# A change to a kernel

A Trainium2 kernel in Tile. Each change is traced through the code before it is run; then its result is given, and at the end why.

## The inputs

From the reference program:

~~~python
D_MODEL = 1024
BATCH = 1
SEQ = 256
DEPTH = 2
HEAD_DIM = 64
MIX_WIDTH = D_MODEL
GROUP_WIDTH = MIX_WIDTH // 2
N_HEADS = GROUP_WIDTH // HEAD_DIM
CONV_WIDTH = 31
MOBA_BLOCK = 256
MOBA_TOPK = 3
MOBA_Q_CHUNK = 32
NSA_KV_HEADS = 2
NSA_KV_WIDTH = NSA_KV_HEADS * HEAD_DIM
NSA_CMP_LEN = 32
NSA_CMP_STRIDE = 16
NSA_CMP_HIDDEN = 256
NSA_SEL_BLOCK = 64
NSA_TOPN = 16
NSA_WINDOW = 512
NSA_Q_CHUNK = 64
NSA_FORCE = 1e4
SWA_KV_HEADS = 2
SWA_KV_WIDTH = SWA_KV_HEADS * HEAD_DIM
SWA_WINDOW = 128
BAND_Q_BLOCK = 128
EPS = 1e-6
NEG = -1e30
TINY = 1e-30
EVEN_SIZES = (GROUP_WIDTH, GROUP_WIDTH, GROUP_WIDTH, GROUP_WIDTH, GROUP_WIDTH, GROUP_WIDTH, GROUP_WIDTH)
ODD_SIZES = (GROUP_WIDTH, NSA_KV_WIDTH, NSA_KV_WIDTH, NSA_KV_WIDTH, NSA_KV_WIDTH, NSA_KV_WIDTH,
             NSA_KV_WIDTH, 3 * N_HEADS, GROUP_WIDTH, GROUP_WIDTH, SWA_KV_WIDTH, SWA_KV_WIDTH, GROUP_WIDTH)
EVEN_IN = sum(EVEN_SIZES)
ODD_IN = sum(ODD_SIZES)
CHUNK = 64
MIX_WIDTH_2 = D_MODEL
D_FF = 2816
def setup_inputs(seed=0):
    out = dict(first_inputs(seed))
    for name, value in second_inputs(seed + 1).items():
        if name != "x":
            out[name + "_2"] = value
    return out
def setup_inputs(seed=0):
    import zlib
    import numpy as np
    out = dict(_drawn_inputs(seed))
    spreads = {}
    factors = {'norm_g': 2.797,
     'a_conv_b': 2.84,
     'a_ln_g': 5.279,
     'a_ln_b': 6.472,
     'b_qnorm_g': 8.0,
     'b_knorm_g': 8.0,
     'c_qnorm_g': 8.0,
     'c_knorm_cmp_g': 43.163,
     'c_knorm_slc_g': 8.0,
     'c_knorm_win_g': 8.0,
     'c_pos_k': 8.0,
     'c_pos_v': 43.056,
     'c_k_b1': 8.0,
     'c_k_b2': 35.782,
     'c_v_b1': 42.148,
     'c_v_b2': 25.993,
     'd_qnorm_g': 8.0,
     'd_knorm_g': 8.0,
     'd_sinks': 47.624,
     'a0_2': 20.44,
     'k_k_2': 200.0,
     'ln_x_b_2': 200.0,
     'ffn1_norm_2': 7.391,
     'mix_norm_2': 2.989,
     'w_lora_up_2': 8.0,
     'a_lora_up_2': 4.396,
     'k_a_2': 8.0,
     'r_k_2': 3.867,
     'ln_x_w_2': 45.834,
     'ffn2_norm_2': 7.537}
    for name, (base, spread) in spreads.items():
        noise = np.random.default_rng([zlib.crc32(name.encode()), seed]).standard_normal(out[name].shape)
        drawn = base * np.exp(spread * noise) if base else spread * noise
        out[name] = jnp.asarray(drawn.astype(out[name].dtype))
    for name, factor in factors.items():
        out[name] = (out[name] * factor).astype(out[name].dtype)
    return out
~~~

## The kernel

This version passes the check below. Parts that the changes do not touch are left out, as marked.

~~~python
import math
from contextlib import ExitStack
import numpy as np
import concourse.bass as bass
import concourse.tile as tile
from concourse import mybir
F32 = mybir.dt.float32
F32R = mybir.dt.float32r
I32 = mybir.dt.int32
AF = mybir.ActivationFunctionType
OP = mybir.AluOpType
AX = mybir.AxisListType
D = 1024
S = 256
# ... lines 15 to 26 left out
class Banks:
    def __init__(self, pool):
        self.pool = pool
    def using(self, **tags):
        self.tags, self.turn = tags, dict.fromkeys(tags, 0)
        return self
    def tile(self, shape, dtype, tag, name):
        banks = self.tags[tag]
        i = banks[self.turn[tag] % len(banks)]
        self.turn[tag] += 1
        return self.pool.tile(shape, dtype, tag=f"bank{i}", name=name)
class Net:
    def __init__(self, ctx, tc, plan, wstream, x, vec, vcols, ident):
# ... lines 40 to 49 left out
        self.keep = ctx.enter_context(tc.tile_pool(name="keep", bufs=1))
        self.ring = ctx.enter_context(tc.tile_pool(name="ring", bufs=1))
        self.banks = Banks(ctx.enter_context(tc.tile_pool(name="banks", bufs=1, space=bass.MemoryType.PSUM)))
# ... lines 53 to 56 left out
        self.vec = self.keep.tile([128, vec.shape[1]], F32, name="vec")
        nc.sync.dma_start(xs[0], x[:, 0:2])
        nc.scalar.dma_start(self.gain0, vec[:, vcols["norm0"]:vcols["norm0"] + KT])
        self.vcols = vcols
        self.ones = self.keep.tile([128, 128], F32, name="ones")
        nc.gpsimd.memset(self.ones, 1.0)
        self.ident = self.keep.tile([128, 128], F32, name="ident")
# ... lines 64 to 74 left out
    def v(self, name, j=0):
        c = self.vcols[name] + j
        return self.vec[:, c:c + 1]
# ... lines 78 to 102 left out
    def mm3(self, out, ah, al, bh, bl, start, stop):
        mm = self.nc.tensor.matmul
        mm(out, ah, bh, start=start, stop=False, skip_group_check=True)
        mm(out, ah, bl, start=False, stop=False, skip_group_check=True)
        mm(out, al, bh, start=False, stop=stop, skip_group_check=True)
    def split(self, pool, src, tag, bufs=1):
        nc = self.nc
        hi = pool.tile(list(src.shape), F32R, tag=tag + "h", name=tag + "h", bufs=bufs)
        lo = pool.tile(list(src.shape), F32R, tag=tag + "l", name=tag + "l", bufs=bufs)
        nc.scalar.copy(hi, src)
        nc.vector.tensor_tensor(lo, src, hi.bitcast(F32), op=OP.subtract)
        return hi, lo
    def scaled(self, gain):
        nc, ring = self.nc, self.ring
        self.h = []
        for k in range(KT):
            x = self.x[k]
            hi = ring.tile([128, S], F32R, tag=f"hh{k}", name=f"hh{k}")
            lo = ring.tile([128, S], F32R, tag=f"hl{k}", name=f"hl{k}")
            g = self.gain0[:, k:k + 1] if gain == "norm0" else self.v(gain, k)
            nc.scalar.activation(hi, x, AF.Copy, scale=g)
            nc.vector.scalar_tensor_tensor(lo, x, g, hi.bitcast(F32), op0=OP.mult, op1=OP.subtract)
            self.h.append((hi, lo))
    def squares(self):
        nc, ring = self.nc, self.ring
# ... lines 128 to 143 stand in the diff
            v.tensor_tensor(t, y, y, op=OP.mult)
            v.scalar_tensor_tensor(t, t, -0.5, a, op0=OP.mult, op1=OP.mult)
            v.scalar_tensor_tensor(y, t, 1.5, y, op0=OP.add, op1=OP.mult)
        return y
    def spread(self, psum, src, tag="ss"):
        ps = psum.tile([128, S], F32, tag=tag, name="spread")
        for tt in range(2):
            self.nc.tensor.transpose(ps[:, tt * 128:tt * 128 + 128], src(tt), self.ident)
        return ps
    def rms_sum(self, psum):
        ps = psum.tile([128, 2], F32, tag="ss", name="ss")
        for tt in range(2):
# ... lines 156 to 158 left out
        self.rstok = self.rsqrt(ps, [128, 2], 1.0 / D, 1e-6, "m")
    def rms_spread(self, psum):
        nc, ring = self.nc, self.ring
        ps = self.spread(psum, lambda tt: self.rstok[:, tt:tt + 1].to_broadcast([128, 128]))
        rs = ring.tile([128, 2, S], F32, tag="rs", name="rs")
        nc.vector.tensor_copy(rs[:, 1], ps)
        nc.scalar.activation(rs[:, 0], ps, AF.Copy, scale=0.5)
        self.rs, self.rs2 = rs[:, 1], rs
        self.rsh, self.rsb = (rs[:, i:i + 1].to_broadcast([128, 2, S]) for i in range(2))
# ... lines 168 to 170 left out
    def ffn(self, tag, gain):
        nc, tc = self.nc, self.tc
        with ExitStack() as c:
# ... lines 174 to 177 left out
            mid = {}
# ... lines 179 to 187 left out
            def gate_up(m):
# ... lines 189 to 193 left out
                self.feature_tiles(ps, (tag, "gu", m), first=m == 0,
                                   mid=(lambda: self.rms_spread(psum)) if m == 2 else None)
# ... lines 196 to 212 left out
    def feature_tiles(self, ps, key, first=False, mid=None):
        mm = self.nc.tensor.matmul
# ... lines 215 to 227 left out
    def proj_t(self, psum, key, ptag="mm", first=False, mid=None):
        ps = psum.tile([128, 2, S], F32, tag=ptag, name="mm")
        self.feature_tiles(ps, key, first, mid)
        return ps
    def lead(self, psum, keys, tags, first=True):
# ... lines 233 to 237 left out
    def proj_n(self, psum, key, mid=None):
        n = self.offs[(*key, 0)][1] * 2 // KT
        ps = psum.tile([128, 2, 256], F32, tag="mm", name="mm")
        mm = self.nc.tensor.matmul
        for tt in range(2):
# ... lines 243 to 254 left out
        ps = [psum.tile([128, n], F32, tag=tag, name="mm") for _ in range(2)]
        mm = self.nc.tensor.matmul
# ... lines 257 to 265 left out
    def ysplit(self, src_fn, k):
        nc, ring = self.nc, self.ring
        hi = ring.tile([128, S], F32R, tag=f"hh{k}", name=f"yh{k}")
        lo = ring.tile([128, S], F32R, tag=f"hl{k}", name=f"yl{k}")
        src = src_fn
        nc.scalar.copy(hi, src)
        nc.vector.tensor_tensor(lo, src, hi.bitcast(F32), op=OP.subtract)
        self.y[k] = (hi, lo)
# ... lines 274 to 277 left out
                ps = psum.tile([128, 2, S], F32, tag=tags[p], name="mm")
# ... lines 279 to 285 left out
    def attend(self, psum, work, q, kT, vN, rq, dist, slopes, pv, first, last, gate=None, sink=None, split=False):
        nc, ident = self.nc, self.ident
# ... lines 288 to 325 left out
        t1 = psum.tile([128, 2, 128], F32, tag="t1", name="t1")
# ... lines 327 to 358 left out
                t = work.tile([128, 2, S], F32, tag="uv", name="uv", bufs=2)
# ... lines 360 to 376 left out
                own = psum.tile([128, S], F32, tag="t1", name="own")
# ... lines 378 to 402 left out
            kn = work.tile([128, 2, 512], F32, name="kn")
# ... lines 404 to 413 left out
            kq = work.tile([128, 2, 512], F32, name="kq")
            nc.scalar.activation(kq, kn, AF.Square)
            rk = work.tile([128, 16], F32, name="rk")
# ... lines 417 to 427 left out
                q2 = work.tile([128, 2, S], F32, tag="uv", name="q2", bufs=2)
# ... lines 429 to 431 left out
                qs = psum.tile([128, 2, 2, 2], F32, tag="ss", name="qs")
# ... lines 433 to 463 left out
                ps = psum.tile([128, S], F32, tag="ss", name="mu")
                for j in range(4):
                    nc.tensor.matmul(ps, ones, cv[:, j], start=(j == 0), stop=(j == 3))
                mu = work.tile([128, S], F32, name="mu")
# ... lines 468 to 471 left out
                ps = psum.tile([128, 2], F32, tag="ss", name="va")
# ... lines 473 to 508 left out
        c0 = self.vcols["pos_" + name]
# ... lines 510 to 518 left out
        ps = psum.tile([128, 256], F32, tag="mm", name="hid")
# ... lines 520 to 528 left out
        ps = psum.tile([128, 2, 30], F32, tag="ss", name="hid")
# ... lines 530 to 537 left out
    def odd(self, tag, gain, cst):
        nc, tc = self.nc, self.tc
        with ExitStack() as c:
# ... lines 541 to 564 left out
            kn = work.tile([128, 2, 6, 64], F32, name="kn")
# ... lines 566 to 577 left out
            kq = work.tile([128, 12, 64], F32, name="kq")
            nc.scalar.activation(kq, k3, AF.Square)
            rk = work.tile([128, 12], F32, name="rk")
            nc.vector.tensor_reduce(rk, kq, op=OP.add, axis=AX.X)
            rk = self.rsqrt(rk, [128, 12], 1.0 / 64, 1e-6, "k")
# ... lines 583 to 587 left out
                ps = psum.tile([128, S], F32, tag="t1", name="tk")
# ... lines 589 to 602 left out
                    qs = psum.tile([128, 2, 2, 2], F32, tag="ss", name="qs")
# ... lines 604 to 613 left out
            def gate(i, t):
                g = work.tile([128, 2, 2], F32, tag="gate", name="gate", bufs=4)
# ... lines 616 to 619 left out
            def unit(t, q, rq, a, pv, first, last, **kw):
                self.attend(psum, work, q[:, t], kT[:, a],
# ... lines 622 to 624 left out
                            pv, first, last, split=True, **kw)
            qd, _, rsd = queries("d")
# ... lines 627 to 631 left out
            ps = psum.tile([128, 15], F32, tag="ss", name="kc")
# ... lines 633 to 640 left out
            ps = psum.tile([128, 15], F32, tag="ss", name="kc")
# ... lines 642 to 654 left out
            ps = psum.tile([128, 64], F32, tag="ss", name="vc")
# ... lines 656 to 689 left out
            ps = psum.tile([128, S], F32, tag="t1", name="tc")
            for tt in range(2):
                nc.tensor.transpose(ps[:120, tt * 128:tt * 128 + 128], pc[:, tt].rearrange("p h c -> p (h c)"), ident)
            nc.scalar.copy(pcT[:120], ps[:120])
            for t in range(4):
                pv = psum.tile([128, S], F32, tag="pv", name="pv")
                unit(t, qc, rsc, 0, pv, True, False, gate=gate(1, t))
                unit(t, qc, rsc, 1, pv, False, False, gate=gate(2, t))
                nc.tensor.matmul(pv, vbd[:120, t].rearrange("p e d -> p (e d)"), pcT[:120], start=False, stop=True,
                                 skip_group_check=True)
                nc.scalar.copy(yb[:, t], pv)
# ... lines 701 to 709 left out
            for k in (4, 5, 6, 7, 0, 1, 2, 3):
                nc.vector.tensor_tensor(yb[:, k], yb[:, k], z[:, k], op=OP.mult)
                self.ysplit(yb[:, k], k)
            self.out_half(psum, tag, 1, ("mm", "s"))
            self.out_half(psum, tag, 0, ("mm", "s"))
    def mix(self, tag, l, cst):
        nc, tc, ident = self.nc, self.tc, self.ident
        e2, blk = cst["e2"], cst["blk64"]
# ... lines 718 to 724 stand in the diff
            half = work.tile([128, 8], F32, name="half")
# ... lines 726 to 740 stand in the diff
            shifted(led[0], wag, 12)
# ... lines 742 to 751 stand in the diff
                    j = 2 * b + u
                    w = slice(j * 128, j * 128 + 128)
                    nc.tensor.matmul(pw[:, u], lora[0:64, w], wag[0:64, 0], start=True, stop=True)
                    nc.tensor.matmul(pa[:, u], lora[64:128, w], wag[64:128, 0], start=True, stop=True)
                for u in range(2):
                    j = 2 * b + u
                    nc.scalar.activation(sw[:, u], pw[:, u], AF.Tanh, bias=half[:, j:j + 1], scale=0.5)
# ... lines 759 to 874 stand in the diff
                        nc.vector.tensor_tensor(x, ps, x, op=OP.add)
                        nc.vector.transpose(flat(xT), flat(x))
# ... lines 877 to 978 stand in the diff
    def retention(self, tag, l, psum, work, cst, units):
        nc = self.nc
        qk = {}
        qs = {}
        def project(name):
            ps = self.proj_t(psum, (tag, name))
            q = qs[name] = work.tile([128, 2, S], F32, tag="pd", name="rx", bufs=2)
            nc.vector.tensor_tensor(q, ps, self.rsb, op=OP.mult)
        def rotate(name):
            q = qs[name]
            ps = psum.tile([128, 2, S], F32, tag="mm", name="rot")
            for u in range(2):
                nc.tensor.matmul(ps[:, u], cst["rot"], q[:, u], start=True, stop=True)
            b = lambda m: m[:, None, :].to_broadcast([128, 2, S])
            o = qk[name] = work.tile([128, 2, S], F32, tag={"rq": "pr", "rk": "pk"}[name], name=name)
            nc.vector.tensor_tensor(o, ps, b(cst["sin"]), op=OP.mult)
            nc.vector.tensor_tensor(q, q, b(cst["cos"]), op=OP.mult)
            nc.vector.tensor_tensor(o, o, q, op=OP.add)
# ... lines 997 to 1003 stand in the diff
                rotate("rk")
# ... lines 1005 to 1019 stand in the diff
            p, j = slice(64 * (h % 2), 64 * (h % 2) + 64), h // 2
            q, k = qk["rq"][p, j], qk["rk"][p, j]
            ps = psum.tile([128, 384], F32, tag="mm", name="rs")
            nc.tensor.matmul(ps[:, 0:256], k[:, 0:128], q, start=True, stop=True)
            nc.tensor.matmul(ps[:, 256:384], k[:, 128:256], q[:, 128:256], start=True, stop=True)
            s = work.tile([128, 384], F32, tag="pz", name="rsc", bufs=2)
            nc.vector.tensor_tensor(s[:, 0:256], ps[:, 0:256], cst["dec"][:, h], op=OP.mult)
            nc.vector.tensor_tensor(s[:, 256:384], ps[:, 256:384], cst["dec"][:, h, 0:128], op=OP.mult)
            return s
        def values(h, s):
            ps = psum.tile([128, S], F32, tag="mm", name="ro")
            w = slice(h * 128, h * 128 + 128)
# ... lines 1032 to 1038 stand in the diff
            for tt in range(2):
                nc.tensor.matmul(ps2[:, tt, h:h + 1], oq[:, tt * 128:tt * 128 + 128], self.ones[:, 0:1], start=True,
                                 stop=True)
        s = [scores(0), scores(1)]
        sq = []
        for h in range(4):
            sq.append(values(h, s[h]))
            if h < 2:
                s.append(scores(h + 2))
# ... lines 1048 to 1050 left out
        rn = self.rsqrt(ps2, [128, 2, 4], 1.0 / 128, 1e-6, "q")
        for h in range(4):
            sp = self.spread(psum, lambda tt: rn[:, tt, h:h + 1].to_broadcast([128, 128]))
            nc.vector.tensor_tensor(o[h], o[h], sp, op=OP.mult)
            nc.vector.tensor_tensor(o[h], o[h], g[:, h], op=OP.mult)
            self.ysplit(o[h], 4 + h)
    def final(self, gain, out):
        nc = self.nc
        psum = self.banks.using(sum=(0,), ss=(1,))
        o = [self.ring.tile([128, 4, S], F32, tag="raw", name="o", bufs=RAW) for _ in range(2)]
        ps = psum.tile([128, 2], F32, tag="sum", name="sum")
        for k in range(KT):
            t = self.ring.tile([128, S], F32, tag=f"hl{k}", name="t")
# ... lines 1064 to 1083 left out
def _out(add, tag, w, order=(0, 1)):
    for half in order:
# ... lines 1086 to 1099 left out
def layout(a):
    stream = []
    def add(key, w, parts=None):
# ... lines 1103 to 1105 left out
    cols, at = [], {}
    def col(name, rows):
        at[name] = sum(c.shape[0] for c in cols)
        cols.append(rows)
    w = a["e_w_in"][0]
    uv, ug, za, q, k, v, zb = (w[:, i * 512:i * 512 + 512] for i in range(7))
# ... lines 1112 to 1119 left out
    for b in (2, 3, 0, 1):
        zz = za if b < 2 else zb
# ... lines 1122 to 1132 left out
    qc, kc, vc, ks, vs, kw, vw, gc, zc, qd, kd, vd, zd = np.split(w, np.cumsum(sizes)[:-1], axis=1)
# ... lines 1134 to 1138 left out
    def heads(name, m):
# ... lines 1140 to 1161 left out
    w2 = np.stack([a["c_k_w2"][0].reshape(2, 128, 64), a["c_v_w2"][0].reshape(2, 128, 64)])
    loras = []
    for i in range(2):
# ... lines 1165 to 1169 left out
        lora = np.concatenate([np.concatenate([g("w_lora_up"), g("a_lora_up")]), g("g_lora_up")], 1)
# ... lines 1171 to 1184 left out
        for name, src in (("na", "ffn1_norm"), ("mix", "mix_norm"), ("nb", "ffn2_norm"), ("mu", "shift_mu"),
                          ("w0", "w0"), ("a0", "a0"), ("kk", "k_k"), ("ka", "k_a"), ("rk", "r_k"),
                          ("lw", "ln_x_w"), ("lb", "ln_x_b")):
# ... lines 1188 to 1204 left out
    t1, t0 = p[:, None] + 128, p[:, None]
# ... lines 1206 to 1208 left out
    pairs = [2.0 ** -(4 * e + t + 1) for t in range(4) for e in range(2)]
# ... lines 1210 to 1220 left out
    lev = [(s // 2 == t // 2) & (s < t)]
# ... lines 1222 to 1226 left out
    half = p % 64 // 32
    c["rot"] = np.zeros((128, 128), f)
    c["rot"][np.where(half == 0, p + 32, p - 32), p] = np.where(half == 0, f(-1), f(1))
    inv = (f(1.0) / np.power(f(10000.0), np.linspace(0.0, 1.0, 32, dtype=f))).astype(f)
# ... lines 1231 to 1239 left out
def network(tc, plan, vcols, ap):
    with ExitStack() as c:
# ... lines 1242 to 1251 left out
        with tc.tile_pool(name="early", bufs=1) as early:
# ... lines 1253 to 1256 left out
        late = c.enter_context(tc.tile_pool(name="late", bufs=1))
        constants(late, MIX_CONST, FOR_MIX)
        for l in range(2):
            cst["lora"] = late.tile([128, 1024], F32, tag="lora", name="lora")
# ... lines 1261 to 1274 left out
    vcols = lay.pop("at")
# ... lines 1276 to 1286 left out
~~~

## The check

Each version is built for the chip and then run in the instruction-level simulator with its race detector on. The run must end, and the outputs must be finite and agree with the reference within bounds. A version can fail by a data race, a semaphore race, a deadlock, NaN or inf, wrong values, a read of memory that it has not written, or a refusal by the build. The simulator fills memory that was never written with NaN and refuses most reads of bytes that still belong to an earlier tile. Tile gives a tile its slot at its first write; tiles of one tag take their slots in the order in which the code first writes them, while other ready work may be reordered; a deadlock over slots is found when the kernel is built.

## Change 1, to the kernel above

~~~diff
--- before.py
+++ after.py
@@ -128,16 +128,19 @@
         self.sq = sq = ring.tile([128, 2, S], F32, tag="sqa", name="sqa")
         nc.scalar.activation(sq, self.xs[0], AF.Square)
         for i in range(1, 4):
-            t = ring.tile([128, 2, S], F32, tag="sqt", name="sqt", bufs=2)
+            t = ring.tile([128, 2, S], F32, tag="sqt", name="sqt", bufs=1)
             nc.scalar.activation(t, self.xs[i], AF.Square)
             nc.vector.tensor_tensor(sq, sq, t, op=OP.add)
-    def rsqrt(self, src, shape, scale, eps, name):
+    def rsqrt(self, src, shape, scale, eps, name, floor=None):
         nc = self.nc
         full = {"k": [128, 16], "q": [128, 2, 4], "m": [128, 2]}[name]
         a, y, t = (self.ring.tile(full, F32, tag=i + name, name=i, bufs=2)[..., :shape[-1]]
                    for i in ("ra", "ry", "rt"))
         v = nc.vector
-        v.tensor_scalar(a, src, scale, eps, op0=OP.mult, op1=OP.add)
+        if floor is None:
+            v.tensor_scalar(a, src, scale, eps, op0=OP.mult, op1=OP.add)
+        else:
+            v.tensor_scalar(a, src, floor, None, op0=OP.max)
         v.tensor_scalar(y.bitcast(I32), a.bitcast(I32), 1, None, op0=OP.logical_shift_right)
         v.tensor_scalar(y.bitcast(I32), y.bitcast(I32), -1.0, float(0x5f3759df), op0=OP.mult, op1=OP.add)
         for _ in range(3):
@@ -718,7 +721,7 @@
         C = 64
         DK = -math.exp(-0.5)
         with ExitStack() as c:
-            psum = self.banks.using(mm=(0, 1), ch=(2, 4), ss=(3,), inv=(5, 6), y=(7,))
+            psum = self.banks.using(mm=(0, 1), ch=(2, 4), ss=(3,), inv=(5, 6), y=(7, 3))
             work = c.enter_context(tc.tile_pool(name="mw", bufs=1))
             gm, lev, eye, scan, rot, cos, sin, dec = (cst[n] for n in MIX_CONST)
             lora = cst["lora"]
@@ -726,15 +729,20 @@
             for i, name in enumerate(("w0", "a0")):
                 c0 = self.vcols[f"{name}{l}"]
                 nc.gpsimd.tensor_scalar(half[:, 4 * i:4 * i + 4], self.vec[:, c0:c0 + 4], 0.5, None, op0=OP.mult)
+            rest = work.tile([128, 18], F32, name="rest")
+            for i, n, name in ((0, 14, "mu"), (14, 4, "ka")):
+                c0 = self.vcols[f"{name}{l}"]
+                nc.gpsimd.tensor_scalar(rest[:, i:i + n], self.vec[:, c0:c0 + n], -1.0, 1.0, op0=OP.mult, op1=OP.add)
             self.scaled(f"mix{l}")
+            heads = [slice(0, 64), slice(64, 128)]
             def shifted(ps, out, mu):
                 pz = work.tile([128, 2, S + 1], F32, tag="pz", name="pz", bufs=2)
                 nc.gpsimd.memset(pz[:, :, 0:1], 0.0)
                 nc.vector.tensor_tensor(pz[:, :, 1:], ps, self.rsb, op=OP.mult)
                 d = work.tile([128, 2, S], F32, tag="pd", name="pd", bufs=2)
-                nc.vector.tensor_tensor(d, pz[:, :, 0:S], pz[:, :, 1:], op=OP.subtract)
-                for u in range(2):
-                    nc.vector.scalar_tensor_tensor(out[:, u], d[:, u], self.v(f"mu{l}", mu + u), pz[:, u, 1:],
+                for u in range(2):
+                    nc.scalar.activation(d[:, u], pz[:, u, 0:S], AF.Copy, scale=self.v(f"mu{l}", mu + u))
+                    nc.vector.scalar_tensor_tensor(out[:, u], pz[:, u, 1:], rest[:, mu + u:mu + u + 1], d[:, u],
                                                    op0=OP.mult, op1=OP.add)
             led = self.lead(psum, [(tag, "wag"), (tag, "k", 0), (tag, "r", 0)], ("mm", "ch", "mm"))
             wag = work.tile([128, 2, S], F32, name="wag")
@@ -742,10 +750,9 @@
             nc.scalar.activation(wag[0:64, 0], wag[0:64, 0], AF.Tanh)
             nc.scalar.activation(wag[:, 1], wag[:, 1], AF.Tanh, scale=0.5)
             nc.scalar.activation(wag[:, 1], wag[:, 1], AF.Copy, scale=0.5, bias=0.5)
-            loras = {}
-            def lora_pair(b, ptag):
-                sw = work.tile([128, 2, S], F32, tag="sw", name="sw")
-                av = work.tile([128, 2, S], F32, tag="av", name="av")
+            def lora_pair(q, b, ptag):
+                sw = work.tile([128, 2, S], F32, tag="sw", name="sw", bufs=2)
+                av = work.tile([128, 2, S], F32, tag="av", name="av", bufs=2)
                 pw = psum.tile([128, 2, S], F32, tag=ptag, name="pw")
                 pa = psum.tile([128, 2, S], F32, tag=ptag, name="pa")
                 for u in range(2):
@@ -759,116 +766,128 @@
                     nc.scalar.activation(av[:, u], pa[:, u], AF.Tanh, bias=half[:, 4 + j:5 + j], scale=0.5)
                 for t in (sw, av):
                     nc.scalar.activation(t, t, AF.Copy, scale=0.5, bias=0.5)
-                loras[2 * b], loras[2 * b + 1] = (sw[:, 0], av[:, 0]), (sw[:, 1], av[:, 1])
+                q.update(sw=sw, av=av)
             def spread2(rn, tag):
-                wide = work.tile([128, 2, 2, 64], F32, tag="wide", name="wide", bufs=2)
-                nc.vector.tensor_copy(wide, rn[:, :, :, None].to_broadcast([128, 2, 2, 64]))
-                return self.spread(psum, lambda tt: wide[:, tt].rearrange("p e d -> p (e d)"), tag)
-            def w4(name, bufs):
-                return work.tile([128, 4, 128], F32, tag=name, name=name, bufs=bufs)
-            def w2(name, bufs):
-                return work.tile([128, 4, 64], F32, tag=name, name=name, bufs=bufs)
-            def operands(q, j, k, r, v):
-                s_, a = loras[j]
-                c4 = lambda t: t.rearrange("p (c t) -> p c t", t=C)
-                ls = work.tile([128, S], F32, tag="ls", name="ls", bufs=2)
-                nc.vector.tensor_tensor_scan(ls, scan, s_, 0.0, op0=OP.mult, op1=OP.add)
-                e1 = work.tile([128, 4, C + 1], F32, tag="e1", name="e1", bufs=2)
+                wide = work.tile([128, 2, 4, 64], F32, tag="pd", name="wide", bufs=2)
+                nc.scalar.copy(wide, rn[:, :, :, None].to_broadcast([128, 2, 4, 64]))
+                ps = psum.tile([128, 2, S], F32, tag=tag, name="spread")
+                for u in range(2):
+                    for tt in range(2):
+                        nc.tensor.transpose(ps[:, u, tt * 128:tt * 128 + 128],
+                                            wide[:, tt, 2 * u:2 * u + 2].rearrange("p e d -> p (e d)"), ident)
+                return ps
+            def by_head(src, tag):
+                ps = psum.tile([128, 2, 2, 2], F32, tag=tag, name="sums")
+                for u in range(2):
+                    for tt in range(2):
+                        nc.tensor.matmul(ps[:, tt, u], src[:, u, tt * 128:tt * 128 + 128], e2, start=True, stop=True)
+                return ps.rearrange("p t u e -> p t (u e)")
+            def two(tag, n, bufs=1):
+                t = work.tile([128, 2, 2, S], F32, tag=tag, name=n, bufs=bufs)
+                return t[:, 0], t[:, 1]
+            def w8(name, n, bufs=2):
+                return work.tile([128, 8, n], F32, tag=name, name=name, bufs=bufs)
+            c8 = lambda t: t.rearrange("p u (c t) -> p (u c) t", t=C)
+            flat = lambda m: m.rearrange("p n t -> p (n t)")
+            def operands(q, b):
+                k, r, v, s_, a = (q[n] for n in ("k", "r", "v", "sw", "av"))
+                ls, em = two("op1", "lsem")
+                kk, kq = two("op2", "kkq")
+                for u in range(2):
+                    nc.vector.tensor_tensor_scan(ls[:, u], scan, s_[:, u], 0.0, op0=OP.mult, op1=OP.add)
+                e1 = work.tile([128, 8, C + 1], F32, tag="e1", name="e1")
                 nc.gpsimd.memset(e1[:, :, 0:1], 1.0)
-                nc.scalar.activation(e1[:, :, 1:], c4(ls), AF.Exp, scale=DK)
-                ec = work.tile([128, 4], F32, tag="ec", name="ec", bufs=4)
-                nc.scalar.copy(ec, e1[:, :, C])
-                em = work.tile([128, S], F32, tag="em", name="em", bufs=2)
+                nc.scalar.activation(e1[:, :, 1:], c8(ls), AF.Exp, scale=DK)
+                ec = work.tile([128, 2, 4], F32, tag="ec", name="ec", bufs=2)
+                nc.scalar.copy(ec, e1[:, :, C].rearrange("p (u c) -> p u c", u=2))
                 nc.scalar.activation(em, ls, AF.Exp, scale=-DK)
-                kk = work.tile([128, S], F32, tag="kk", name="kk", bufs=2)
-                nc.vector.tensor_scalar(kk, k, self.v(f"kk{l}", j), None, op0=OP.mult)
-                kq = work.tile([128, S], F32, tag="kq", name="kq", bufs=2)
+                for u in range(2):
+                    nc.scalar.activation(kk[:, u], k[:, u], AF.Copy, scale=self.v(f"kk{l}", 2 * b + u))
                 nc.scalar.activation(kq, kk, AF.Square)
                 yield
-                ps = psum.tile([128, 2, 2], F32, tag="inv", name="kn")
-                for tt in range(2):
-                    nc.tensor.matmul(ps[:, tt], kq[:, tt * 128:tt * 128 + 128], e2, start=True, stop=True)
-                rn = work.tile([128, 2, 2], F32, tag="rn", name="rn", bufs=2)
-                nc.vector.tensor_scalar(rn, ps, 1e-24, None, op0=OP.max)
-                rn = self.rsqrt(rn, [128, 2, 2], 1.0, 0.0, "q")
+                rn = self.rsqrt(by_head(kq, "inv"), [128, 2, 4], 1.0, 0.0, "q", floor=1e-24)
+                kh = work.tile([128, 2, S], F32, tag="kh", name="kh")
+                for u in range(2):
+                    nc.scalar.activation(kh[:, u], a[:, u], AF.Identity, scale=self.v(f"ka{l}", 2 * b + u),
+                                         bias=rest[:, 14 + 2 * b + u:15 + 2 * b + u])
+                nc.vector.tensor_tensor(kh, kh, k, op=OP.mult)
+                for u in range(2):
+                    nc.vector.scalar_tensor_tensor(kq[:, u], r[:, u], self.v(f"rk{l}", 2 * b + u), kh[:, u],
+                                                   op0=OP.mult, op1=OP.mult)
                 yield
                 sp = spread2(rn, "inv")
                 nc.vector.tensor_tensor(kk, kk, sp, op=OP.mult)
-                kh = work.tile([128, S], F32, tag="kh", name="kh", bufs=2)
-                nc.vector.tensor_scalar(kh, a, -1.0, self.v(f"ka{l}", j), op0=OP.add, op1=OP.mult)
-                nc.vector.scalar_tensor_tensor(kh, kh, 1.0, k, op0=OP.add, op1=OP.mult)
-                nc.vector.scalar_tensor_tensor(kq, r, self.v(f"rk{l}", j), kh, op0=OP.mult, op1=OP.mult)
-                yield
-                ps = psum.tile([128, S], F32, tag="inv", name="bonus")
+                ps = psum.tile([128, 2, S], F32, tag="inv", name="bonus")
                 nc.tensor.matmul(ps, blk, kq, start=True, stop=True)
-                bonus = work.tile([128, S], F32, tag="bonus", name="bonus", bufs=4)
-                nc.vector.tensor_tensor(bonus, ps, v[:, 0:S], op=OP.mult)
-                nc.scalar.activation(bonus, bonus, AF.Identity, bias=self.v(f"lb{l}", j))
-                ar, bk, bh = w4("ar", 4), w4("bk", 2), w4("bh", 2)
-                nc.vector.scalar_tensor_tensor(ar[:, :, 0:64], c4(kk), -1.0, e1[:, :, 0:C], op0=OP.mult, op1=OP.mult)
-                nc.vector.tensor_tensor(ar[:, :, 64:128], c4(r), e1[:, :, 1:], op=OP.mult)
+                ar, bk = w8("ar", 128), w8("bk", 128)
+                nc.vector.scalar_tensor_tensor(ar[:, :, 0:64], c8(kk), -1.0, e1[:, :, 0:C], op0=OP.mult, op1=OP.mult)
                 nc.vector.tensor_tensor(a, kk, a, op=OP.mult)
-                for e in range(2):
-                    p = slice(64 * e, 64 * e + 64)
-                    bs, ks = slice(64 * e, 64 * e + 64), slice(64 - 64 * e, 128 - 64 * e)
-                    nc.vector.tensor_tensor(bk[p, :, bs], c4(a)[p], c4(em)[p], op=OP.mult)
-                    nc.vector.tensor_tensor(bk[p, :, ks], c4(kh)[p], c4(em)[p], op=OP.mult)
-                nc.vector.tensor_tensor(bh, bk, ec[:, :, None].to_broadcast([128, 4, 128]), op=OP.mult)
-                q.update(ec=ec, bonus=bonus, ar=ar, bk=bk, bh=bh, v=v)
-            def chunks(q, j):
-                ar, bk, bh, v = (q[n] for n in ("ar", "bk", "bh", "v"))
-                gr = []
-                for e in range(2):
-                    p = slice(64 * e, 64 * e + 64)
+                nc.vector.tensor_tensor(bk[:, :, 0:64], c8(a), c8(em), op=OP.mult)
+                nc.vector.tensor_tensor(bk[:, :, 64:128], c8(kh), c8(em), op=OP.mult)
+                nc.vector.tensor_tensor(ar[:, :, 64:128], c8(r), e1[:, :, 1:], op=OP.mult)
+                bonus = work.tile([128, 2, S], F32, tag="bonus", name="bonus", bufs=2)
+                nc.vector.tensor_tensor(bonus, ps, v, op=OP.mult)
+                for u in range(2):
+                    nc.scalar.activation(bonus[:, u], bonus[:, u], AF.Identity, bias=self.v(f"lb{l}", 2 * b + u))
+                q.update(ec=ec, bonus=bonus, ar=ar, bk=bk)
+            def pairs(name, lhs, rhs, tag="inv"):
+                ps = psum.tile([128, 8, 64], F32, tag=tag, name=name)
+                for n in range(8):
+                    for e, p in enumerate(heads):
+                        nc.tensor.matmul(ps[p, n], lhs(e, p, n), rhs(e, p, n), start=True, stop=True)
+                return ps
+            def chunks(q, b):
+                ar, bk, v = (q[n] for n in ("ar", "bk", "v"))
+                gb, gk = w8("gb", 128), w8("gk", 128)
+                for u in range(2):
                     yield
-                    ps = psum.tile([128, 4, 128], F32, tag="inv", name="gram")
+                    m = slice(4 * u, 4 * u + 4)
+                    pb = psum.tile([128, 4, 128], F32, tag="inv", name="gram")
+                    pk = psum.tile([128, 4, 128], F32, tag="inv", name="gram")
                     for n in range(4):
-                        nc.tensor.matmul(ps[:, n], bk[p, n], ar[p, n], start=True, stop=True)
-                    g = w4(f"gr{e}", 2)
-                    nc.vector.tensor_tensor(g, ps, gm[:, None, :].to_broadcast([128, 4, 128]), op=OP.mult)
-                    gr.append(g)
-                uv = w4("uv", 2)
-                yield
-                ps = psum.tile([128, 4, 128], F32, tag="inv", name="vt")
-                for n in range(4):
-                    nc.tensor.transpose(ps[:, n], v[:, 64 * n:64 * n + 128], ident)
-                nc.scalar.copy(uv[0:64, :, 64:128], ps[0:64, :, 64:128])
-                nc.scalar.copy(uv[64:128, 1:4, 0:64], ps[64:128, 0:3, 0:64])
-                nc.scalar.copy(uv[64:128, 0, 0:64], ps[64:128, 3, 0:64])
-                nbk = w4("nbk", 2)
-                yield
-                ps = psum.tile([128, 4, 128], F32, tag="inv", name="bt")
-                for n in range(4):
-                    nc.tensor.transpose(ps[:, n], bh[:, n], ident)
-                nc.scalar.copy(nbk, ps)
-                z0 = w2("z0", 2)
-                yield
-                ps = psum.tile([128, 4, 64], F32, tag="inv", name="z0")
-                for n in range(4):
+                        for e, p in enumerate(heads):
+                            nc.tensor.matmul(pb[p, n], bk[p, 4 * u + n, 0:64], ar[p, 4 * u + n], start=True, stop=True)
+                        for e, p in enumerate(heads):
+                            nc.tensor.matmul(pk[heads[1 - e], n], bk[p, 4 * u + n, 64:128], ar[p, 4 * u + n],
+                                             start=True, stop=True)
+                    for g, ps in ((gb, pb), (gk, pk)):
+                        nc.vector.tensor_tensor(g[:, m], ps, gm[:, None, :].to_broadcast([128, 4, 128]), op=OP.mult)
+                b8 = lambda m: m[:, None, :].to_broadcast([128, 8, 64])
+                x, xT = w8("x", 64, 1), w8("xT", 64)
+                nc.vector.tensor_tensor(xT, gb[:, :, 0:64], b8(lev[:, 0]), op=OP.mult)
+                nc.vector.tensor_tensor(xT, xT, b8(eye), op=OP.add)
+                nc.vector.transpose(flat(x), flat(xT))
+                vt = work.tile([128, 2, 4, 64], F32, tag="vt", name="vt", bufs=2)
+                nbk = work.tile([128, 8, 2, 64], F32, tag="nbk", name="nbk", bufs=2)
+                def values():
+                    ps = psum.tile([128, 2, 2, 128], F32, tag="inv", name="vt")
+                    for u in range(2):
+                        for i in range(2):
+                            nc.tensor.transpose(ps[:, u, i], v[:, u, 128 * i:128 * i + 128], ident)
+                    for i, p in enumerate(heads):
+                        for e in range(2):
+                            nc.scalar.copy(vt[heads[1 - e], :, i::2], ps[p, :, :, heads[e]])
+                def updates(u):
+                    m = slice(4 * u, 4 * u + 4)
+                    ps = psum.tile([128, 4, 128], F32, tag="inv", name="bt")
+                    for n in range(4):
+                        nc.tensor.transpose(ps[:, n], bk[:, 4 * u + n], ident)
+                    nc.scalar.copy(nbk[:, m, 0], ps[:, :, 0:64])
                     for e in range(2):
-                        p, o = slice(64 * e, 64 * e + 64), slice(64 - 64 * e, 128 - 64 * e)
-                        nc.tensor.matmul(ps[p, n], gr[e][o, n, 0:64], uv[o, n, p], start=True, stop=True)
-                nc.scalar.copy(z0, ps)
-                x, xT, t1 = w2("x", 2), w2("xT", 2), w2("t1", 2)
-                b4 = lambda m: m[:, None, :].to_broadcast([128, 4, 64])
-                for e in range(2):
-                    p = slice(64 * e, 64 * e + 64)
-                    nc.vector.tensor_tensor(xT[p], gr[e][p, :, 0:64], lev[p, 0, None, :].to_broadcast([64, 4, 64]),
-                                            op=OP.mult)
-                nc.vector.tensor_tensor(xT, xT, b4(eye), op=OP.add)
-                flat = lambda m: m.rearrange("p n t -> p (n t)")
-                nc.vector.transpose(flat(x), flat(xT))
-                def pairs(name, lhs, rhs):
-                    ps = psum.tile([128, 4, 64], F32, tag="inv", name=name)
-                    for n in range(4):
-                        for e in range(2):
-                            p = slice(64 * e, 64 * e + 64)
-                            nc.tensor.matmul(ps[p, n], lhs(e, p, n), rhs(e, p, n), start=True, stop=True)
-                    return ps
+                        nc.scalar.copy(nbk[heads[1 - e], m, 1], ps[heads[e], :, 64:128])
+                def first():
+                    ps = pairs("z0", lambda e, p, n: gk[heads[1 - e], n, 0:64],
+                               lambda e, p, n: vt[heads[1 - e], n // 4, n % 4])
+                    z0 = q["z0"] = work.tile([128, 2, 4, 64], F32, tag="z0", name="z0", bufs=2)
+                    nc.scalar.copy(z0.rearrange("p u n t -> p (u n) t"), ps)
+                side = [values, lambda: updates(0), lambda: updates(1), first]
+                t1 = w8("t1", 64, 1)
                 for s in range(1, 6):
                     yield
-                    ps = pairs("t1", lambda e, p, n: gr[e][p, n, 0:64], lambda e, p, n: x[p, n])
-                    nc.vector.tensor_tensor(t1, ps, b4(lev[:, s]), op=OP.mult)
+                    ps = pairs("t1", lambda e, p, n: gb[p, n, 0:64], lambda e, p, n: x[p, n])
+                    nc.vector.tensor_tensor(t1, ps, b8(lev[:, s]), op=OP.mult)
+                    if side:
+                        side.pop(0)()
                     yield
                     if s < 5:
                         ps = pairs("dx", lambda e, p, n: xT[p, n], lambda e, p, n: t1[p, n])
@@ -877,102 +896,104 @@
                     else:
                         ps = pairs("dx", lambda e, p, n: t1[p, n], lambda e, p, n: xT[p, n])
                         nc.vector.tensor_tensor(xT, ps, xT, op=OP.add)
-                q.update(gr=gr, uv=uv, nbk=nbk, z0=z0, xT=xT)
-            def chain(q, j, py):
-                uv, gr, ar = q["uv"], q["gr"], q["ar"]
+                q.update(gb=gb, gk=gk, vt=vt, nbk=nbk, xT=xT)
+            def chain(q, b):
+                gb, gk, vt, nbk, ar, xT, ec = (q[n] for n in ("gb", "gk", "vt", "nbk", "ar", "xT", "ec"))
+                y, ut = two("bk", "uy", 2)
+                ut = ut.rearrange("p u (c t) -> p u c t", t=C)
+                py = psum.tile([128, 2, S], F32, tag="y", name="y")
+                mm = nc.tensor.matmul
+                each = [(u, e, heads[e], heads[1 - e]) for u in range(2) for e in range(2)]
                 st = None
-                half = [slice(0, 64), slice(64, 128)]
                 for n in range(4):
-                    z = q["z0"][:, n]
+                    z = q["z0"][:, :, n]
                     if n:
                         yield
-                        ps = psum.tile([128, 64], F32, tag="ch", name="z")
-                        for p in half:
-                            nc.tensor.matmul(ps[p], ar[p, n, 0:64], st[p], start=True, stop=True)
-                        zz = work.tile([128, 64], F32, tag="zz", name="zz", bufs=2)
+                        ps = psum.tile([128, 2, 64], F32, tag="ch", name="z")
+                        for u, e, p, o in each:
+                            mm(ps[p, u], ar[p, 4 * u + n, 0:64], st[p, u], start=True, stop=True)
+                        zz = work.tile([128, 2, 64], F32, tag="zz", name="zz", bufs=2)
                         nc.vector.tensor_tensor(zz, ps, z, op=OP.add)
                         z = zz
                     yield
-                    ps = psum.tile([128, 64], F32, tag="ch", name="u")
-                    for p in half:
-                        nc.tensor.matmul(ps[p], q["xT"][p, n], z[p], start=True, stop=True)
-                    nc.vector.tensor_copy(uv[0:64, n, 0:64], ps[0:64])
-                    nc.scalar.copy(uv[64:128, n, 64:128], ps[64:128])
+                    ps = psum.tile([128, 2, 64], F32, tag="ch", name="u")
+                    for u, e, p, o in each:
+                        mm(ps[p, u], xT[p, 4 * u + n], z[p, u], start=True, stop=True)
+                    nc.vector.tensor_copy(ut[:, :, n], ps)
                     if n < 3:
                         yield
-                        ps = psum.tile([128, 64], F32, tag="ch", name="s")
-                        for p in half:
-                            nc.tensor.matmul(ps[p], q["nbk"][:, n, p], uv[:, n, p], start=True, stop=True)
-                        s2 = work.tile([128, 64], F32, tag="st", name="st", bufs=4)
+                        ps = psum.tile([128, 2, 64], F32, tag="ch", name="s")
+                        for u, e, p, o in each:
+                            mm(ps[p, u], nbk[o, 4 * u + n, e], vt[o, u, n], start=(u == 0), stop=False,
+                               skip_group_check=True)
                         if n:
-                            nc.vector.scalar_tensor_tensor(s2, st, q["ec"][:, n:n + 1], ps,
-                                                           op0=OP.mult, op1=OP.add)
-                        else:
-                            nc.vector.tensor_copy(s2, ps)
+                            for u, e, p, o in each:
+                                mm(ps[p, u], ident[p, p], st[p, u], start=False, stop=False, skip_group_check=True)
+                        for u, e, p, o in each:
+                            mm(ps[p, u], nbk[p, 4 * u + n, e], ut[p, u, n], start=False, stop=True,
+                               skip_group_check=True)
+                        s2 = work.tile([128, 2, 64], F32, tag="st", name="st", bufs=6)
+                        nc.vector.tensor_tensor(s2, ps, ec[:, :, n, None].to_broadcast([128, 2, 64]), op=OP.mult)
                     t = slice(64 * n, 64 * n + 64)
-                    for e, p in enumerate(half):
-                        if n:
-                            nc.tensor.matmul(py[p, t], st[p], ar[p, n, 64:128], start=True, stop=False,
-                                             skip_group_check=True)
-                        nc.tensor.matmul(py[p, t], uv[:, n, p], gr[e][:, n, 64:128], start=(n == 0), stop=True,
-                                         skip_group_check=True)
-                    st = s2
-                y = work.tile([128, S], F32, tag="yy", name="yy", bufs=4)
+                    for u, e, p, o in each:
+                        mm(py[p, u, t], vt[o, u, n], gk[o, 4 * u + n, 64:128], start=(n == 0 and u == 0), stop=False,
+                           skip_group_check=True)
+                    if n:
+                        for u, e, p, o in each:
+                            mm(py[p, u, t], st[p, u], ar[p, 4 * u + n, 64:128], start=False, stop=False,
+                               skip_group_check=True)
+                    for u, e, p, o in each:
+                        mm(py[p, u, t], ut[p, u, n], gb[p, 4 * u + n, 64:128], start=False, stop=True,
+                           skip_group_check=True)
+                    if n < 3:
+                        st = s2
                 nc.scalar.copy(y, py)
                 yield
-                ps = psum.tile([128, S], F32, tag="ch", name="mean")
-                nc.tensor.matmul(ps, blk, y, start=True, stop=True)
+                ps = psum.tile([128, 2, S], F32, tag="ch", name="mean")
+                mm(ps, blk, y, start=True, stop=True)
                 nc.vector.scalar_tensor_tensor(y, ps, -1.0 / 64, y, op0=OP.mult, op1=OP.add)
-                y2 = w2("t1", 2).rearrange("p n t -> p (n t)")
+                y2 = w8("t1", 64, 1).rearrange("p (u c) t -> p u (c t)", u=2)
                 nc.scalar.activation(y2, y, AF.Square)
                 yield
-                ps = psum.tile([128, 2, 2], F32, tag="ch", name="var")
-                for tt in range(2):
-                    nc.tensor.matmul(ps[:, tt], y2[:, tt * 128:tt * 128 + 128], e2, start=True, stop=True)
-                rn = self.rsqrt(ps, [128, 2, 2], 1.0 / 64, 64e-5, "q")
+                rn = self.rsqrt(by_head(y2, "ch"), [128, 2, 4], 1.0 / 64, 64e-5, "q")
                 yield
                 sp = spread2(rn, "ch")
                 nc.vector.tensor_tensor(y, y, sp, op=OP.mult)
-                nc.vector.scalar_tensor_tensor(y, y, self.v(f"lw{l}", j), q["bonus"], op0=OP.mult, op1=OP.add)
+                for u in range(2):
+                    nc.vector.scalar_tensor_tensor(y[:, u], y[:, u], self.v(f"lw{l}", 2 * b + u), q["bonus"][:, u],
+                                                   op0=OP.mult, op1=OP.add)
                 yield
-                ps = psum.tile([128, S], F32, tag="ch", name="gate")
-                nc.tensor.matmul(ps, lora[:, 512 + j * 128:640 + j * 128], wag[:, 1], start=True, stop=True)
+                ps = psum.tile([128, 2, S], F32, tag="ch", name="gate")
+                for u in range(2):
+                    j = 2 * b + u
+                    mm(ps[:, u], lora[:, 512 + j * 128:640 + j * 128], wag[:, 1], start=True, stop=True)
                 nc.vector.tensor_tensor(y, ps, y, op=OP.mult)
                 q["y"] = y
             def together(*steps):
                 steps = list(steps)
                 while steps:
                     steps = [g for g in steps if next(g, self) is not self]
-            t = {}
+            units = [{}, {}]
             def project(name, b):
+                q = units[b]
                 mid = None
                 if name == "v":
                     if b:
-                        lora_pair(1, "mm")
+                        lora_pair(q, 1, "mm")
                     else:
-                        mid = lambda: lora_pair(0, "inv")
+                        mid = lambda: lora_pair(q, 0, "inv")
                 ps = led["kr".index(name) + 1] if b == 0 and name in "kr" else self.proj_t(psum, (tag, name, b), mid=mid)
-                t[name] = work.tile([128, 2, S + (C if name == "v" else 0)], F32, tag="p" + name, name="p" + name, bufs=1)
-                shifted(ps, t[name][:, :, 0:S], {"r": 0, "k": 4, "v": 8}[name] + 2 * b)
-                if name == "v":
-                    nc.scalar.copy(t["v"][:, :, S:], t["v"][:, :, 0:C])
-            units = [{} for _ in range(4)]
-            def stage(f, b):
-                return [f(units[j], j, *([t[n][:, j % 2, 0:S + (C if n == "v" else 0)] for n in "krv"]
-                                         if f is operands else [])) for j in (2 * b, 2 * b + 1)]
-            def chains(b):
-                py = psum.tile([128, 2, S], F32, tag="y", name="y")
-                return [chain(units[j], j, py[:, j % 2]) for j in (2 * b, 2 * b + 1)]
+                q[name] = work.tile([128, 2, S], F32, tag="p" + name, name="p" + name, bufs=2 if name == "v" else 1)
+                shifted(ps, q[name], {"r": 0, "k": 4, "v": 8}[name] + 2 * b)
             for name in "krv":
                 project(name, 0)
-            together(*stage(operands, 0))
-            together(*stage(chunks, 0))
+            together(operands(units[0], 0))
+            together(chunks(units[0], 0))
             for name in "krv":
                 project(name, 1)
-            together(*chains(0))
-            together(*stage(operands, 1))
-            together(*stage(chunks, 1))
-            together(*chains(1))
+            together(operands(units[1], 1))
+            together(chunks(units[1], 1))
+            together(*(chain(units[b], b) for b in range(2)))
             self.retention(tag, l, psum, work, dict(rot=rot, cos=cos, sin=sin, dec=dec), units)
             self.out_half(psum, tag, 0, ("mm", "inv"))
             self.out_half(psum, tag, 1, ("mm", "inv"))
@@ -997,7 +1018,7 @@
         project("rq")
         project("rk")
         rotate("rq")
-        v = work.tile([128, 2, 512], F32, name="rv")
+        v = work.tile([128, 2, 512], F32, tag="op1", name="rv")
         for b in range(2):
             ps = self.proj_n(psum, (tag, "rv", b))
             if b == 0:
@@ -1005,15 +1026,15 @@
             for tt in range(2):
                 nc.scalar.activation(v[:, tt, 256 * b:256 * b + 256], ps[:, tt], AF.Copy,
                                      scale=self.rstok[:, tt:tt + 1])
-        g = work.tile([128, 4, S], F32, name="rg")
+        g = work.tile([128, 4, S], F32, tag="op2", name="rg")
         for b in range(2):
             ps = self.proj_t(psum, (tag, "rg", b))
             t = work.tile([128, 2, S], F32, tag="pd", name="rgt", bufs=2)
             nc.vector.tensor_tensor(t, ps, self.rsh, op=OP.mult)
             self.half_silu(g[:, 2 * b:2 * b + 2], t)
         for j in range(4):
-            self.ysplit(units[j]["y"], j)
-        op = [work.tile([128, 2, S], F32, tag=n, name="ro") for n in ("sw", "av")]
+            self.ysplit(units[j // 2]["y"][:, j % 2], j)
+        op = [work.tile([128, 2, S], F32, tag=n, name="ro", bufs=2) for n in ("sw", "av")]
         o = [op[h // 2][:, h % 2] for h in range(4)]
         ps2 = psum.tile([128, 2, 4], F32, tag="ss", name="rss")
         def scores(h):
@@ -1032,7 +1053,7 @@
             nc.tensor.matmul(ps, v[:, 0, w], s[:, 0:256], start=True, stop=False, skip_group_check=True)
             nc.tensor.matmul(ps[:, 128:256], v[:, 1, w], s[:, 256:384], start=False, stop=True, skip_group_check=True)
             nc.scalar.copy(o[h], ps)
-            oq = work.tile([128, S], F32, tag="kq", name="oq", bufs=2)
+            oq = work.tile([128, S], F32, tag="zz", name="oq", bufs=2)
             nc.scalar.activation(oq, ps, AF.Square)
             return oq
         def norms(h, oq):
~~~

### Trace

1. Hunks in order.
- `squares`: `sqt` goes to bufs=1. `rsqrt` gains `floor`.
- `mix` banks: `y=(7, 3)`; bank 3 is also `ss`.
- New `rest` [128,18]; `shifted` moves the mu product to ScalarE.
- `lora_pair`: `sw`, `av` bufs=2, stored per unit.
- `spread2`, `by_head`, `two`, `w8`, `operands`: two j per unit; tags op1, op2, e1, kh, ar, bk; `bh` removed.
- `pairs`, `chunks`: PSUM [128,8,64]; tags gb, gk, x, xT, vt, nbk, z0, t1.
- `chain`: `y`, `ut` on tag bk; PSUM groups `s` (ch banks 2, 4), `py` (banks 7, 3).
- Schedule: both chains run last, interleaved.
- `retention`: `rv` on op1, `rg` on op2, `ro` bufs=2, `oq` on zz.

2. Arithmetic. `rest` = 1-mu, 1-ka, written by GpSimd before `shifted`. `out = pz[1:]*(1-mu) + mu*pz[0:S]`, the old value; mu 12+u reaches column 13 < 14. `kh = (a*ka + 1-ka)*k`, equal to ((a-1)ka+1)k. Old state: st*ec + (bk*ec)^T uv. New: (K^T V + st + B^T U)*ec with ec on the state's partition. Equal. `floor` gives max(src, 1e-24) as before.

3. Head layouts. `pb[p]` holds B rows of head e on heads[e]; `pk[heads[1-e]]` holds K rows on the other half. `vt[heads[1-e], u, 2i'+i]` takes `ps[p_i, u, i', heads[e]]`: token 128i'+64i, chunk 2i'+i, matches `i::2`. After the `bk` transpose, partitions 0:64 are B tokens, 64:128 K tokens, columns are channels.
- `nbk[0:64, m, 0]` = B head 0; `nbk[64:128, m, 0]` = K head 0.
- e=0: `nbk[64:128, m, 1]` = B head 1; e=1: `nbk[0:64, m, 1]` = K head 1.
- `nbk[p, ., e]` is B and `nbk[o, ., e]` is K for both e, as `chain` uses them.
`gm` is now applied to B rows and K rows on both halves. The old code put B on either half too, so one mask served both; its definition is left out.

4. Do slots cycle? Tag bk, 2 slots: bk0, bk1, uy0, uy1. bk0 is last read in `updates` of unit 0, bk1 in unit 1's, both before the chains; uy sizes are 4 KiB, equal. `x` and `t1` at bufs=1 are finished inside `chunks`; y2 of chain 0 is read by `by_head` in the next round, while y2 of chain 1 is written in the same round.
- Order: y2_0 (ScalarE), y2_1 waits for by_head_0's matmuls, which need a ch bank.
- mean_0 bank A, mean_1 bank B, sums_0 bank A, freed by the vector op on mean_0. That op does not depend on y2_1. No cycle.
- `wide` for unit 0 follows y2_1 on ScalarE; nothing y2_1 awaits lies behind it.
`ar`, `gb`, `gk`, `vt`, `nbk`, `z0`, `xT`, `ec`, `bonus` have 2 slots for 2 live units. `py` of chain 1 takes bank 3, released by its copy before retention's `ps2`.

5. The inv ring. `sp` bank A, `bonus` ps bank B read late but before `chunks`. `pb`, `pk` take both banks, released by the mask multiply. `first` runs at s=4, after `values` at s=1; `side` empties. `led[1]` on ch is consumed in `project("k", 0)`.

6. Written-bits of `s`. The Trainium skill, PSUM — Partial Sum Buffer: a start clears bits for the whole bank on the quadrants written; without start a matmul overwrites where the bit is clear. Order: (u0,e0) starts, clearing partitions 0:64; (u0,e1) starts, clearing 64:128; u=1 lands in columns 64:128 with clear bits and overwrites; ident and ut terms add. Correct. `py`: starts at n=0, u=0 for both halves; [128,2,256] fp32 is one 2 KiB bank; n=1..3 write fresh columns first without start, overwrite, then add. The banks 7 and 3 see no other start meanwhile. Values hold.

7. Row tiles. The same page says two TensorE writes from different row tiles into one bank × quadrant collide, and TensorE matmuls get queue order only under Tile. Old code: every `ps[p]` had either one row tile per quadrant (`z0`: output p from rows o only) or full 128-row operands (`uv[:, n, p]`). New code checked:
- `pb[p]` from rows p, `pk[o]` from rows p, `z0` ps[p] from rows o: one row tile per quadrant each.
- `s`, n=0: `mm(ps[p, u], nbk[o, ...], vt[o, ...])` writes partitions 0:64 from rows 64:128 (e=0). The third loop `mm(ps[p, u], nbk[p, ...], ut[p, ...])` writes partitions 0:64 of the same bank, same columns, from rows 0:64.
- n≥1: `ident[p, p]` term from rows p follows the rows-o term directly: (u1,e0) rows 64:128 into partitions 0:64, then (u1,e1), then (u0,e0) rows 0:64 into partitions 0:64.
- `py` repeats this: `vt[o]` term, then `st[p]`, `ut[p]` terms on `py[p]`.

8. Does a wait close it? At n=0 the third loop waits on VectorE's copy into `ut`, which follows the `u` matmul. If the rows-o matmuls are issued after that `u` matmul, as written, the wait says nothing of their completion. The scheduler may hoist them, since they need only `nbk`, `vt` and the bank; the bank of s_0 is the one u_0 held (u_0 A, u_1 B, s_0 A), so they come after the copy out of it. The `ut` wait is then already met and the two row tiles run back to back into bank A, quadrants 0 and 1. The Trainium skill, TensorE: Matmul & The Clock Gate, has matmuls on distinct row groups running concurrently, starts about 4 ns apart; completion in order does not prevent overlap. No line separates them; `skip_group_check` adds no wait. This is a PSUM bank conflict at the first `s` of chain 0.

9. Build. [128,8,64] fp32 and [128,2,256] are 2 KiB; `blk` matmuls have 512 columns, at the limit. Two-input vector ops start on partition 0. PSUM writes are fp32. The SBUF total cannot be formed from the printed lines; gb/gk 16 KiB, nbk 8, z0 4 replace similar or smaller old tiles, offset by op1/op2 reuse for `rv`, `rg`. Whether the builder refuses mixed row tiles itself is not shown.

10. Retention. `oq`: four tiles on two zz slots, bufs=2 as with kq; the `norms` calls are left out. `rv` takes op1 after em's last read; `rg` takes op2 after kk, kq.

11. Weighing. Values, bits and slots close. The one fault is step 8: rows-o and rows-p matmuls accumulating into one bank × quadrant with only queue order, as written in `s` and `py`. The forecast is a PSUM bank conflict, met first in chain 0 at n=0; a pass or a build refusal remain if the check treats this pair otherwise.

Verdict before the run: it fails with a data race (chance of passing: 36 in 100).

### Result

The version failed with a data race.

~~~text
PsumBankConflict: PSUM bank conflict (core 0): PE WRITE(s_7699) and the earlier PE WRITE(s_7699) both use PSUM bank 1, partitions 0-31, and nothing orders them: the earlier instruction is PE instruction #4438 and engine PE is only synchronized with PE instructions through #4423. PSUM collision: two Tensor Engine matmuls from different row tiles (stationary operands at SBUF partitions 64 and 0, tiling mode 64x64) write the same PSUM bank quadrant (partitions 0-63 and 0-63) without ordering. The PE array runs different row tiles of one tiling mode concurrently; on trn2 this is NRT error 1004 (PSUM_COLLISION) at 4 or more fp32 columns per matmul and silently wrong sums at 1-2 columns.
Prior Instruction I-7702 :  PE Matmult out=[dt.float32@s_7699_set+64:[[128, 64], [1, 64]]] in=[dt.float32@vt_6890_set+33024:[[512, 64], [1, 64]], dt.float32@nbk_6891_set+66048:[[1024, 64], [1, 64]]] start_tensor_calc=False stop_tensor_calc=False tile_size=(64, 64) tile_position=(64, 0) 
Current Instruction I-7704 :  PE Matmult out=[dt.float32@s_7699_set:[[128, 64], [1, 64]]] in=[dt.float32@uy_7683_set+512:[[1024, 64], [1, 64]], dt.float32@nbk_6891_set:[[1024, 64], [1, 64]]] start_tensor_calc=False stop_tensor_calc=True tile_size=(64, 64) tile_position=(0, 0) 
~~~

## Trying a fix

Steps 7 and 8 found it: I-7702 is the `vt[o]` term of (u=1, e=0), rows 64-127; I-7704 is the `ut[p]` term of (u=0, e=0), rows 0-63. Both write `s_7699`, partitions 0-63. Keeping the K-side operands on `heads[e]` gives each quadrant one row tile, also in `py`.

~~~diff
--- before.py
+++ after.py
@@ -849,5 +849,5 @@
                             nc.tensor.matmul(pb[p, n], bk[p, 4 * u + n, 0:64], ar[p, 4 * u + n], start=True, stop=True)
                         for e, p in enumerate(heads):
-                            nc.tensor.matmul(pk[heads[1 - e], n], bk[p, 4 * u + n, 64:128], ar[p, 4 * u + n],
+                            nc.tensor.matmul(pk[p, n], bk[p, 4 * u + n, 64:128], ar[p, 4 * u + n],
                                              start=True, stop=True)
                     for g, ps in ((gb, pb), (gk, pk)):
@@ -867,5 +867,5 @@
                     for i, p in enumerate(heads):
                         for e in range(2):
-                            nc.scalar.copy(vt[heads[1 - e], :, i::2], ps[p, :, :, heads[e]])
+                            nc.scalar.copy(vt[heads[e], :, i::2], ps[p, :, :, heads[e]])
                 def updates(u):
                     m = slice(4 * u, 4 * u + 4)
@@ -873,10 +873,9 @@
                     for n in range(4):
                         nc.tensor.transpose(ps[:, n], bk[:, 4 * u + n], ident)
-                    nc.scalar.copy(nbk[:, m, 0], ps[:, :, 0:64])
-                    for e in range(2):
-                        nc.scalar.copy(nbk[heads[1 - e], m, 1], ps[heads[e], :, 64:128])
+                    for i in range(2):
+                        for p in heads:
+                            nc.scalar.copy(nbk[p, m, i], ps[heads[i], :, p])
                 def first():
-                    ps = pairs("z0", lambda e, p, n: gk[heads[1 - e], n, 0:64],
-                               lambda e, p, n: vt[heads[1 - e], n // 4, n % 4])
+                    ps = pairs("z0", lambda e, p, n: gk[p, n, 0:64], lambda e, p, n: vt[p, n // 4, n % 4])
                     z0 = q["z0"] = work.tile([128, 2, 4, 64], F32, tag="z0", name="z0", bufs=2)
                     nc.scalar.copy(z0.rearrange("p u n t -> p (u n) t"), ps)
@@ -925,5 +924,5 @@
                         ps = psum.tile([128, 2, 64], F32, tag="ch", name="s")
                         for u, e, p, o in each:
-                            mm(ps[p, u], nbk[o, 4 * u + n, e], vt[o, u, n], start=(u == 0), stop=False,
+                            mm(ps[p, u], nbk[p, 4 * u + n, 1], vt[p, u, n], start=(u == 0), stop=False,
                                skip_group_check=True)
                         if n:
@@ -931,5 +930,5 @@
                                 mm(ps[p, u], ident[p, p], st[p, u], start=False, stop=False, skip_group_check=True)
                         for u, e, p, o in each:
-                            mm(ps[p, u], nbk[p, 4 * u + n, e], ut[p, u, n], start=False, stop=True,
+                            mm(ps[p, u], nbk[p, 4 * u + n, 0], ut[p, u, n], start=False, stop=True,
                                skip_group_check=True)
                         s2 = work.tile([128, 2, 64], F32, tag="st", name="st", bufs=6)
@@ -937,5 +936,5 @@
                     t = slice(64 * n, 64 * n + 64)
                     for u, e, p, o in each:
-                        mm(py[p, u, t], vt[o, u, n], gk[o, 4 * u + n, 64:128], start=(n == 0 and u == 0), stop=False,
+                        mm(py[p, u, t], vt[p, u, n], gk[p, 4 * u + n, 64:128], start=(n == 0 and u == 0), stop=False,
                            skip_group_check=True)
                     if n:
~~~

Every term of `s`, `py`, `z0` and the grams now reads rows p and writes partitions p, so queue order suffices. Index 0 of `nbk` is B and index 1 is K, each on its head's half. The old kernel applied `gm` to B and K on both halves, so the move keeps the mask right. Tile sizes and start flags stay. The risk left is a later fault that the conflict hid, in the interleaved chains, retention's reused slots or the accuracy of the unscaled sum. Chance of passing: 85 in 100.

The patched version passed the check.

The pass confirms that the `s` conflict is gone and that values hold with the new halves of `gk`, `vt` and `nbk`; the patched version was not run on a chip. The patch cures the fault and adds no wait. It keeps the whole change, at four copies in `updates` instead of three. The `py` hunk was not tested alone. `o` stays unused in `each`.

## Why change 1 failed

The Trainium skill, PSUM — Partial Sum Buffer, gives the rule: TensorE writes from different row tiles of one tiling mode must not meet unordered in one bank × quadrant. The old `s` group took 128-row operands such as `uv[:, n, p]`, so it never mixed row tiles. A chip is at risk too: these matmuls write 64 columns, and that page records error 1004 from 4 columns up (the failing version was not run on a chip).

The trace in hindsight. Steps 7 and 8 decided it. The reported pair has disjoint columns, 64:128 and 0:64, so the fault needs no shared element.

Step 7, "The same page says ... queue order only under Tile": the collision is that page's rule, while queue order is how Tile treats two TensorE accesses to one bank; the message shows the missing order.

Step 7's survey of the old code covers `ps[p]` but leaves out `py[p, t]`, which took both kinds: 64-row `st[p]`, then 128-row `uv[:, n, p]`. These are not two row tiles of one tiling mode, and the old kernel passed the check.

The doubts of steps 9 and 11 are settled: the build accepted the kernel and its space. Steps 3 and 10 rested on left-out lines (`gm`, the `norms` calls); the patched version passed with both as they are.

To carry over. When matmuls of fewer than 128 rows write one PSUM bank, for instance after a 128-row matmul is split in two, list for each output quadrant the start partition of every matmul's operands. Two different starts within one tiling mode can collide in that bank and quadrant even on disjoint columns, unless a wait for the earlier matmul's completion or an explicit drain separates them.
